# A change to a kernel

A Trainium2 kernel in Tile. Each change is traced through the code before it is run; then its result is given, and at the end why.

## The inputs

From the reference program:

~~~python
D_MODEL = 1024
BATCH = 1
SEQ = 1024
DEPTH = 1
D_SSM = 384
SSM_GROUP = 16
N_SSM_GROUPS = D_SSM // SSM_GROUP
SSM_STATE = 64
POOL_WINDOWS = (2, 4, 8, 16)
N_POOL_GROUPS = len(POOL_WINDOWS)
POOL_GROUP = 64
D_POOL = N_POOL_GROUPS * POOL_GROUP
MAX_WINDOW = max(POOL_WINDOWS)
SGU_HEADS = 6
SGU_HEAD_DIM = 64
D_SGU = SGU_HEADS * SGU_HEAD_DIM
CHUNK = 128
D_MIX = D_SSM + D_POOL + D_SGU
D_IN = D_SSM + D_POOL + 2 * D_SGU
D_FF = ((8 * D_MODEL // 3 + 255) // 256) * 256
EPS = 1e-6
kernel_name = "hybrid_s5_pool_sgu_trunk"
_first_inputs = setup_inputs
_narrow_inputs = setup_inputs
~~~

The reference program's inputs, by name, type and shape:

~~~text
x: float32 [1, 1024, 1024]
g_mix: float32 [1, 1024]
w_in: float32 [1, 1024, 1408]
A_re: float32 [1, 24, 64]
A_im: float32 [1, 24, 64]
log_dt: float32 [1, 24]
B_re: float32 [1, 24, 64, 16]
B_im: float32 [1, 24, 64, 16]
C_re: float32 [1, 24, 16, 64]
C_im: float32 [1, 24, 16, 64]
D_skip: float32 [1, 384]
w_glu: float32 [1, 384, 384]
b_glu: float32 [1, 384]
w_pool: float32 [1, 4, 64, 64]
pool_scale: float32 [1, 256]
sgu_ln_g: float32 [1, 384]
sgu_ln_b: float32 [1, 384]
w_spatial: float32 [1, 6, 128, 128]
b_spatial: float32 [1, 6, 128]
w_out: float32 [1, 1024, 1024]
g_ffn: float32 [1, 1024]
w_gate: float32 [1, 1024, 2816]
w_up: float32 [1, 1024, 2816]
w_down: float32 [1, 2816, 1024]
g_final: float32 [1024]
~~~

## The kernel

This version passes the check below. Lines that stand in the diff are not repeated here, as marked.

~~~python
import math
from contextlib import ExitStack
import numpy as np
import concourse.bass as bass
import concourse.tile as tile
from concourse import mybir
from concourse._compat import with_exitstack
F32 = mybir.dt.float32
F32R = mybir.dt.float32r
I32 = mybir.dt.int32
AF = mybir.ActivationFunctionType
ALU = mybir.AluOpType
PSUM = bass.MemoryType.PSUM
P = 128
D = 1024
NT = 1024
KD = D // P
DFF = 2816
NF = DFF // P
D_SSM = 384
G = 24
CH = 16
NS = 64
L = 8
EPS = 1e-6
WINDOWS = (2, 4, 8, 16)
@with_exitstack
def trunk(ctx: ExitStack, tc: tile.TileContext, A, O, dump=None):
    nc = tc.nc
    V, S, GP, PE, SY = nc.vector, nc.scalar, nc.gpsimd, nc.tensor, nc.sync
    mult, add, sub = ALU.mult, ALU.add, ALU.subtract
    def dbg(name, ap):
        if dump and name in O:
            SY.dma_start(O[name], ap)
# ... lines 35 to 53 stand in the diff
        vh = pool.tile(shape, F32, tag="rs_v", name="rs_v", bufs=2)
        V.tensor_single_scalar(bits, src.bitcast(I32), 1, ALU.logical_shift_right)
        V.tensor_scalar(bits, bits, -1, 0x5F3759DF, mult, add)
        eng.tensor_scalar(vh, src, -0.5, None, mult)
        y = bits.bitcast(F32)
        for it in range(3):
            eng.tensor_tensor(t, y, y, mult)
# ... lines 61 to 67 stand in the diff
    def exp_(dst, x, e):
        k, r, q, s1, s2 = sm("ek"), sm("er"), sm("eq"), sm("es1", I32), sm("es2", I32)
        e.tensor_scalar(x, x, -250.0, 100.0, ALU.max, ALU.min)
        e.tensor_scalar(k, x, 1.4426950408889634, 12582912.0, mult, add)
        e.tensor_scalar(k, k, 12582912.0, None, sub)
        e.scalar_tensor_tensor(r, k, -0.693359375, x, mult, add)
        e.scalar_tensor_tensor(r, k, 2.12194440e-4, r, mult, add)
        e.tensor_scalar(q, r, 1.9875691500e-4, None, mult)
        for c in (1.3981999507e-3, 8.3334519073e-3, 4.1665795894e-2, 1.6666665459e-1, 5.0000001201e-1, 1.0):
            e.scalar_tensor_tensor(q, q, c, r, add, mult)
        e.tensor_scalar(q, q, 1.0, None, add)
        e.tensor_scalar(r, k, -126.0, 127.0, ALU.max, ALU.min)
        e.tensor_tensor(k, k, r, sub)
        e.tensor_scalar(k, k, -126.0, 127.0, ALU.max, ALU.min)
        e.tensor_scalar(s1, r, 127.0, 8388608.0, add, mult)
        e.tensor_scalar(s2, k, 127.0, 8388608.0, add, mult)
        e.tensor_tensor(q, q, s1.bitcast(F32), mult)
        e.tensor_tensor(dst, q, s2.bitcast(F32), mult)
    def sincos(sn, cs, th, e):
        k, r, z, h, m, n, t, u = (sm(x) for x in ("sk", "sr", "sz", "sh", "smm", "snn", "st", "su"))
        RND = 12582912.0
        e.tensor_scalar(k, th, 2.0 / math.pi, RND, mult, add)
        e.tensor_scalar(k, k, RND, None, sub)
        e.scalar_tensor_tensor(r, k, -1.5703125, th, mult, add)
        e.scalar_tensor_tensor(r, k, -4.837512969970703125e-4, r, mult, add)
        e.scalar_tensor_tensor(r, k, -7.54978995489188216e-8, r, mult, add)
        e.tensor_tensor(z, r, r, mult)
        e.tensor_scalar(t, z, -1.9515295891e-4, 8.3321608736e-3, mult, add)
        e.tensor_tensor(t, t, z, mult)
        e.scalar_tensor_tensor(t, t, -1.6666654611e-1, z, add, mult)
        e.tensor_tensor(t, t, r, mult)
        e.tensor_tensor(r, t, r, add)
        e.tensor_scalar(u, z, 2.443315711809948e-5, -1.388731625493765e-3, mult, add)
        e.tensor_tensor(u, u, z, mult)
        e.scalar_tensor_tensor(u, u, 4.166664568298827e-2, z, add, mult)
        e.scalar_tensor_tensor(u, u, -0.5, z, add, mult)
        e.tensor_scalar(u, u, 1.0, None, add)
        e.tensor_scalar(h, k, 0.5, 0.25, mult, sub)
        e.tensor_scalar(h, h, RND, RND, add, sub)
        e.scalar_tensor_tensor(m, h, -2.0, k, mult, add)
        e.tensor_scalar(n, m, -1.0, 1.0, mult, add)
        e.tensor_scalar(t, h, 0.5, 0.25, mult, sub)
        e.tensor_scalar(t, t, RND, RND, add, sub)
        e.scalar_tensor_tensor(h, t, -2.0, h, mult, add)
        e.tensor_scalar(h, h, -2.0, 1.0, mult, add)
        e.tensor_tensor(n, n, h, mult)
        e.tensor_tensor(m, m, h, mult)
        e.tensor_tensor(sn, r, n, mult)
        e.tensor_tensor(t, u, m, mult)
        e.tensor_tensor(sn, sn, t, add)
        e.tensor_tensor(cs, u, n, mult)
        e.tensor_tensor(t, r, m, mult)
# ... lines 120 to 129 stand in the diff
        exp_(dt, ldt, e)
        e.tensor_tensor(th, a_im, dt, mult)
        e.tensor_tensor(mag, a_re, dt, mult)
        exp_(mag, mag, e)
        sincos(sn, cs, th, e)
        e.memset(pw_r[:, 0], 1.0)
        e.memset(pw_i[:, 0], 0.0)
        ar, ai = pw_r[:, 1], pw_i[:, 1]
        e.tensor_tensor(ar, mag, cs, mult)
        e.tensor_tensor(ai, mag, sn, mult)
        e.tensor_tensor(den, a_re, a_re, mult)
        e.tensor_tensor(t, a_im, a_im, mult)
        e.tensor_tensor(den, den, t, add)
        V.reciprocal(den, den)
        e.scalar_tensor_tensor(t, ar, -1.0, a_re, add, mult)
        e.tensor_tensor(u, ai, a_im, mult)
        e.tensor_tensor(t, t, u, add)
        e.tensor_tensor(f_re, t, den, mult)
        e.tensor_tensor(u, ai, a_re, mult)
        e.scalar_tensor_tensor(t, ar, -1.0, a_im, add, mult)
        e.tensor_tensor(u, u, t, sub)
        e.tensor_tensor(u, u, den, mult)
        e.tensor_scalar(f_ims, u, sgn, None, mult)
        t4, u4 = (const.tile([P, 4, G], F32, tag="pt_" + x, name="pt_" + x) for x in "tu")
        for m in (1, 2, 4):
            br = pw_r[:, m:m + 1, :].to_broadcast([P, m, G])
            bi = pw_i[:, m:m + 1, :].to_broadcast([P, m, G])
            sr, si = pw_r[:, 1:m + 1], pw_i[:, 1:m + 1]
            e.tensor_tensor(t4[:, :m], sr, br, mult)
            e.tensor_tensor(u4[:, :m], si, bi, mult)
            e.tensor_tensor(pw_r[:, m + 1:2 * m + 1], t4[:, :m], u4[:, :m], sub)
# ... lines 161 to 245 stand in the diff
            S.activation(xr, xr, AF.Square)
            GP.tensor_tensor(sqs, sqs, xr, add)
# ... lines 248 to 255 stand in the diff
    msq = const.tile([P, 8], F32, tag="msq", name="msq")
    V.tensor_scalar(msq, pq, 1.0 / D, EPS, mult, add)
# ... lines 258 to 266 stand in the diff
    zdram = dram.tile([D_SSM, 8, P], F32, name="zdram")
    zf = [slot([P, 8, P], F32, f"zf{m}") for m in range(3)]
    for m in range(3):
        for h in range(2):
            hs = slice(h * 512, (h + 1) * 512)
# ... lines 272 to 389 stand in the diff
    S.dma_start(wpr, A["wpool"])
    S.dma_start(pinv, A["pinv"])
    S.copy(wph[:, 0], wpr)
    GP.tensor_tensor(wph[:, 1], wpr, wph[:, 0], sub)
    yT = {}
    def yt(k, h):
        if (k, h) not in yT:
            yT[k, h] = slot([P, 2, 512], F32R, f"yT{k}_{h}")
# ... lines 398 to 407 stand in the diff
        else:
# ... lines 409 to 417 stand in the diff
        for h in range(2):
            hs = slice(h * 512, (h + 1) * 512)
            pz = px(f"pl{m}{h}")
            mm3(pz, wph[:, 0, m], wph[:, 1, m], ph[:, hs], pl[:, hs], True, True)
            y = yt(3 + m, h)
            S.mul(y[:, 0], pz, pscale[:, m:m + 1])
# ... lines 424 to 435 stand in the diff
        for i in range(3):
            V.tensor_tensor(gu[:, i * P:(i + 1) * P], gu[:, i * P:(i + 1) * P], mx[i][:, n], mult)
            PE.transpose(pt[:, i * P:(i + 1) * P], gu[:, i * P:(i + 1) * P], ident)
        h, c = n // 4, slice((n % 4) * P, (n % 4) * P + P)
        for i in range(3):
# ... lines 441 to 446 stand in the diff
    def load_wo(k, h):
        raw = pb.tile([P, 512], F32, tag="oraw", name=f"oraw{k}_{h}", bufs=2)
        SY.dma_start(raw, A["w_out"][k * P:(k + 1) * P, h * 512:(h + 1) * 512])
        w = pb.tile([P, 2, 512], F32R, tag="wo", name=f"wo{k}_{h}", bufs=6)
        S.copy(w[:, 0], raw)
        V.tensor_tensor(w[:, 1], raw, w[:, 0], sub)
        return w
    x1 = {}
    def x1v(n, h):
        t = x1[h, n // 2]
        return t[:, n % 2]
    def out_part(ks, first, after=None):
        for h in range(2):
# ... lines 460 to 466 stand in the diff
                for q, k in enumerate(ks):
                    y = yt(k, n // 4)
                    mm3(pz, y[:, 0, c], y[:, 1, c], w[k][:, 0], w[k][:, 1], q == 0, q == len(ks) - 1)
                V.tensor_tensor(x1v(n, h), pz, x1v(n, h), add)
# ... lines 471 to 530 stand in the diff
        SY.dma_start(raw[:, 0:384], A["w_glu"][k * P:(k + 1) * P])
        w = pb.tile([P, 2, 512], F32R, tag="wo", name=f"wg{k}", bufs=6)
        S.copy(w[:, 0, 0:384], raw[:, 0:384])
        V.tensor_tensor(w[:, 1, 0:384], raw[:, 0:384], w[:, 0, 0:384], sub)
        wg.append(w)
    for h in range(2):
        hs = slice(h * 512, (h + 1) * 512)
        for m in range(3):
# ... lines 539 to 553 stand in the diff
    def rms_tok(n, junk):
        ss = vec.tile([P, 2], F32, tag="ss2", name=f"ss{n}", bufs=3)
        r = vec.tile([P, 1], F32, tag="rr", name=f"rr{n}", bufs=3)
        for h in range(2):
            S.activation(junk[:, h], x1v(n, h), AF.Square, accum_out=ss[:, h:h + 1])
        V.tensor_tensor(ss[:, 0:1], ss[:, 0:1], ss[:, 1:2], add)
        V.tensor_scalar(ss[:, 0:1], ss[:, 0:1], 1.0 / D, EPS, mult, add)
        rsqrt(r, ss[:, 0:1], [P, 1], vec, V)
        return r
    def ffn_norm(n):
        hn = slot([P, 2, 512], F32, f"hn{n}")
        r = rms_tok(n, hn)
        for h in range(2):
            V.scalar_tensor_tensor(hn[:, h], x1v(n, h), r, gff[:, h], mult, mult)
        for h in range(2):
            pt = px(f"h2t{n}{h}")
            for q in range(4):
# ... lines 571 to 578 stand in the diff
    pc = ctx.enter_context(tc.tile_pool(name="pc", bufs=1, reuse_waits="tile"))
    psC = ctx.enter_context(tc.tile_pool(name="psC", bufs=1, space=PSUM, reuse_waits="tile"))
    def split_w(src, name):
        raw = pc.tile([P, 1024], F32, tag="raw", name="r" + name, bufs=3)
        SY.dma_start(raw, src)
        hi, lo = slot([P, 1024], F32R, "h" + name), slot([P, 1024], F32R, "l" + name)
        S.copy(hi, raw)
        V.tensor_tensor(lo, raw, hi, sub)
        return hi, lo
    def split_d(src, name):
        raw = pc.tile([P, 1024], F32, tag="raw", name="r" + name, bufs=3)
        SY.dma_start(raw, src)
        hi = pc.tile([P, 1024], F32R, tag="wd", name="h" + name, bufs=4)
        lo = pc.tile([P, 1024], F32R, tag="wd", name="l" + name, bufs=4)
        S.copy(hi, raw)
        V.tensor_tensor(lo, raw, hi, sub)
        return hi, lo
    act = {}
    def gate_up(f):
        w = [split_w(A["w_gu"][f, :, j], f"gu{f}_{j}") for j in range(2)]
        ah, al = slot([P, NT], F32R, f"ah{f}"), slot([P, NT], F32R, f"al{f}")
        act[f] = (ah, al)
        for h in range(2):
            hs = slice(h * 512, (h + 1) * 512)
            pz = [psC.tile([P, 512], F32, tag="pg", name=f"gu{f}{h}{j}", bufs=5) for j in range(2)]
            for j in range(2):
# ... lines 605 to 611 stand in the diff
            S.copy(ah[:, hs], t)
            V.tensor_tensor(al[:, hs], t, ah[:, hs], sub)
    gfin = None
    def down(fs, last):
        w = {f: split_d(A["w_down"][f * P:(f + 1) * P], f"d{f}") for f in fs}
        for n in range(8):
            c = slice(n * P, (n + 1) * P)
            for h in range(2):
                hs = slice(h * 512, (h + 1) * 512)
                pz = psC.tile([P, 512], F32, tag="pd", name=f"d{fs[0]}{n}{h}", bufs=3)
                for q, f in enumerate(fs):
                    ah, al = act[f]
                    mm3(pz, ah[:, c], al[:, c], w[f][0][:, hs], w[f][1][:, hs], q == 0, q == len(fs) - 1)
                V.tensor_tensor(x1v(n, h), pz, x1v(n, h), add)
            if last:
                o = slot([P, 2, 512], F32, f"o{n}")
                r = rms_tok(n, o)
                for h in range(2):
                    V.scalar_tensor_tensor(o[:, h], x1v(n, h), r, gfin[:, h], mult, mult)
                (SY if n % 2 else S).dma_start(O["out"][:, n], o)
    for f in range(NF):
        gate_up(f)
        if f >= 2 and f % 2 == 0:
            down([f - 2, f - 1], False)
    gfin = slot([P, 2, 512], F32, "gfin")
    SY.dma_start(gfin, A["g_final"])
    down([NF - 2, NF - 1], True)
def layout(i):
    f = np.float32
    a = {}
    x = np.asarray(i["x"], f)[0]
    a["xT"] = x.reshape(NT, KD, P).transpose(2, 1, 0)
    a["xtok"] = x.reshape(8, P, D).transpose(1, 0, 2)
    a["w_in"] = i["w_in"][0]
    a["w_out"] = i["w_out"][0]
    a["w_glu"] = i["w_glu"][0]
    wg = i["w_gate"][0].reshape(KD, P, NF, P).transpose(2, 1, 0, 3).reshape(NF, P, 1, KD * P)
    wu = i["w_up"][0].reshape(KD, P, NF, P).transpose(2, 1, 0, 3).reshape(NF, P, 1, KD * P)
    a["w_gu"] = np.concatenate([wg, wu], axis=2)
    a["w_down"] = i["w_down"][0]
    a["g_ffn"] = np.broadcast_to(i["g_ffn"][0].reshape(1, 2, 512), (P, 2, 512))
    a["g_final"] = np.broadcast_to(i["g_final"].reshape(1, 2, 512), (P, 2, 512))
    a["lngb"] = np.broadcast_to(np.stack([i["sgu_ln_g"][0], i["sgu_ln_b"][0]])[None], (P, 2, 384))
    a["wsT"] = i["w_spatial"][0].transpose(2, 0, 1)
    a["mask"] = np.triu(np.ones((P, P), f))
    a["ident"] = np.eye(P, dtype=f)
    pc = np.zeros((P, 32), f)
    pc[:, 0:8] = i["g_mix"][0].reshape(KD, P).T
    pc[:, 8:10] = i["pool_scale"][0].reshape(2, P).T
    pc[:, 10:13] = i["b_glu"][0].reshape(3, P).T
    pc[:, 13:19] = i["b_spatial"][0].T
# ... lines 663 to 668 stand in the diff
    for g in range(4):
        o = (g % 2) * 64
        wp[o:o + 64, g // 2, o:o + 64] = i["w_pool"][0][g]
    a["wpool"] = wp
    are, aim = i["A_re"][0].T, i["A_im"][0].T
    ldt = np.broadcast_to(i["log_dt"][0][None], (P, G))
    a["ssm"] = np.stack([np.concatenate([are, are]), np.concatenate([aim, aim]), ldt], axis=1)
    bre, bim = i["B_re"][0].transpose(1, 0, 2), i["B_im"][0].transpose(1, 0, 2)
    cre, cim = i["C_re"][0].transpose(2, 0, 1), i["C_im"][0].transpose(2, 0, 1)
    a["sB"] = np.stack([np.concatenate(z) for z in ((bre, bim), (bim, bre), (cre, cim), (cim, cre))], axis=1)
    a["dskip"] = np.broadcast_to(i["D_skip"][0].reshape(1, G, CH), (CH, G, CH))
    return {k: np.ascontiguousarray(v, dtype=f) for k, v in a.items()}
def unlayout(o):
    return np.ascontiguousarray(np.asarray(o).transpose(1, 0, 2).reshape(1, NT, D))
def kernel(**inputs):
    import concourse.bacc as _bacc
    from concourse.bass_utils import run_bass_kernel_spmd as _run
    nc = _bacc.Bacc("TRN2", target_bir_lowering=False, num_devices=1)
# ... lines 687 to 693 stand in the diff
~~~

## The check

Each version is built for the chip and then run in the instruction-level simulator with its race detector on. The run must end, and the outputs must be finite and agree with the reference within bounds. A version can fail by a data race, a semaphore race, a deadlock, NaN or inf, wrong values, a read of memory that it has not written, or a refusal by the build. The simulator fills memory that was never written with NaN and refuses most reads of bytes that still belong to an earlier tile. Tile gives a tile its slot at its first write; tiles of one tag take their slots in the order in which the code first writes them, while other ready work may be reordered; a deadlock over slots is found when the kernel is built.

## Change 1, to the kernel above

~~~diff
--- before.py
+++ after.py
@@ -35,19 +35,22 @@
     const = ctx.enter_context(tc.tile_pool(name="const", bufs=1))
     bigp = ctx.enter_context(tc.tile_pool(name="bigp", bufs=1))
     dram = ctx.enter_context(tc.tile_pool(name="dram", bufs=1, space=bass.MemoryType.DRAM))
-    s4 = ctx.enter_context(tc.tile_pool(name="s4", bufs=23))
+    s4 = ctx.enter_context(tc.tile_pool(name="s4", bufs=1))
     def slot(shape, dt, name):
-        return s4.tile(shape, dt, tag="s4", name=name)
+        return s4.tile(shape, dt, tag="s4", name=name, bufs=12)
+    def slot5(shape, dt, name):
+        return s4.tile(shape, dt, tag="s5", name=name, bufs=11)
     ident = const.tile([P, P], F32, tag="ident", name="ident")
     ones = const.tile([P, P], F32, tag="ones", name="ones")
     pcol = const.tile([P, 32], F32, tag="pcol", name="pcol")
     ssm = const.tile([P, 3, G], F32, tag="ssm", name="ssm")
     lngb = const.tile([P, 2, 384], F32, tag="lngb", name="lngb")
     S.dma_start(pcol, A["pcol"])
-    S.dma_start(ident, A["ident"])
     GP.memset(ones, 1.0)
+    warm = const.tile([P, 1], F32, tag="warm", name="warm")
+    S.activation(warm, ones[:, 0:1], AF.Square)
     g_mix, pscale, b_glu, bsp = pcol[:, 0:8], pcol[:, 8:10], pcol[:, 10:13], pcol[:, 13:19]
-    winv, sgn = pcol[:, 19:21], pcol[:, 21:22]
+    winv, sgn, nsgn = pcol[:, 19:21], pcol[:, 21:22], pcol[:, 22:23]
     def rsqrt(dst, src, shape, pool, eng):
         bits = pool.tile(shape, I32, tag="rs_i", name="rs_i", bufs=2)
         t = pool.tile(shape, F32, tag="rs_t", name="rs_t", bufs=2)
@@ -61,7 +64,6 @@
             eng.tensor_tensor(t, t, vh, mult)
             o = dst if it == 2 else y
             eng.scalar_tensor_tensor(o, t, 1.5, y, add, mult)
-    S.dma_start(ssm, A["ssm"])
     a_re, a_im, ldt = ssm[:, 0], ssm[:, 1], ssm[:, 2]
     def sm(name, dt=F32):
         return const.tile([P, G], dt, tag="sm_" + name, name="sm_" + name)
@@ -120,10 +122,12 @@
         e.tensor_tensor(cs, cs, t, sub)
     pw_r = const.tile([P, 9, G], F32, tag="pw_r", name="pw_r")
     pw_i = const.tile([P, 9, G], F32, tag="pw_i", name="pw_i")
-    pw_is = const.tile([P, 9, G], F32, tag="pw_is", name="pw_is")
+    pr_r = const.tile([P, 8, G], F32, tag="pr_r", name="pr_r")
+    pr_is = const.tile([P, 8, G], F32, tag="pr_is", name="pr_is")
     mag8 = sm("mag8")
     f_re, f_ims = sm("fre"), sm("fims")
-    e1c, e1s = sm("e1c"), sm("e1s")
+    ec = const.tile([P, 7, G], F32, tag="ec", name="ec")
+    es = const.tile([P, 7, G], F32, tag="es", name="es")
     def ssm_params(e):
         dt, mag, th = sm("dt"), sm("mag"), sm("th")
         sn, cs, t, u, den = sm("sn"), sm("cs"), sm("t1"), sm("t2"), sm("den")
@@ -161,85 +165,90 @@
             e.tensor_tensor(t4[:, :m], sr, bi, mult)
             e.tensor_tensor(u4[:, :m], si, br, mult)
             e.tensor_tensor(pw_i[:, m + 1:2 * m + 1], t4[:, :m], u4[:, :m], add)
-        e.tensor_scalar(pw_is, pw_i, sgn, None, mult)
+        for t in range(8):
+            e.tensor_copy(pr_r[:, t], pw_r[:, 7 - t])
+            e.tensor_scalar(pr_is[:, t], pw_i[:, 7 - t], sgn, None, mult)
         e.tensor_tensor(mag, mag, mag, mult)
         e.tensor_tensor(mag, mag, mag, mult)
         e.tensor_tensor(mag8, mag, mag, mult)
-        e.tensor_copy(e1c, cs)
-        e.tensor_copy(e1s, sn)
-        for _ in range(3):
-            csquare(e, e1c, e1s)
-    def csquare(e, c, s):
-        t, u = sm("q1"), sm("q2")
+        csquare(e, cs, sn, cs, sn)
+        csquare(e, cs, sn, cs, sn)
+        csquare(e, cs, sn, ec[:, 0], es[:, 0])
+        for q in range(6):
+            csquare(e, ec[:, q], es[:, q], ec[:, q + 1], es[:, q + 1])
+    def csquare(e, c, s, oc, os):
+        t, u, w = sm("q1"), sm("q2"), sm("q3")
         e.tensor_tensor(t, c, c, mult)
         e.tensor_tensor(u, s, s, mult)
-        e.tensor_tensor(s, c, s, mult)
-        e.tensor_scalar(s, s, 2.0, None, mult)
-        e.tensor_tensor(c, t, u, sub)
-        e.tensor_tensor(t, c, c, mult)
-        e.tensor_tensor(u, s, s, mult)
-        e.tensor_tensor(t, t, u, add)
-        e.tensor_scalar(t, t, -0.5, 1.5, mult, add)
-        e.tensor_tensor(c, c, t, mult)
-        e.tensor_tensor(s, s, t, mult)
+        e.scalar_tensor_tensor(w, c, 2.0, s, mult, mult)
+        e.tensor_tensor(t, t, u, sub)
+        e.tensor_tensor(u, t, t, mult)
+        e.tensor_tensor(os, w, w, mult)
+        e.tensor_tensor(u, u, os, add)
+        e.tensor_scalar(u, u, -0.5, 1.5, mult, add)
+        e.tensor_tensor(oc, t, u, mult)
+        e.tensor_tensor(os, w, u, mult)
     G8 = 8
-    def tables(e):
-        tc_, ts_ = [], []
-        tmp = slot([P, G8, 64], F32, "tb_tmp")
-        for i in range(3):
-            c, s = slot([P, G8, P], F32, f"tabc{i}"), slot([P, G8, P], F32, f"tabs{i}")
-            gs = slice(i * G8, (i + 1) * G8)
-            e.memset(c[:, :, 0:1], 1.0)
-            e.memset(s[:, :, 0:1], 0.0)
-            tc_.append(c)
-            ts_.append(s)
-        m = 1
-        while m < P:
-            for i in range(3):
-                gs = slice(i * G8, (i + 1) * G8)
-                c, s = tc_[i], ts_[i]
-                bc = e1c[:, gs].unsqueeze(2).to_broadcast([P, G8, m])
-                bs = e1s[:, gs].unsqueeze(2).to_broadcast([P, G8, m])
-                o = slice(m, 2 * m)
-                e.tensor_tensor(c[:, :, o], c[:, :, 0:m], bc, mult)
-                e.tensor_tensor(tmp[:, :, 0:m], s[:, :, 0:m], bs, mult)
-                e.tensor_tensor(c[:, :, o], c[:, :, o], tmp[:, :, 0:m], sub)
-                e.tensor_tensor(s[:, :, o], s[:, :, 0:m], bc, mult)
-                e.tensor_tensor(tmp[:, :, 0:m], c[:, :, 0:m], bs, mult)
-                e.tensor_tensor(s[:, :, o], s[:, :, o], tmp[:, :, 0:m], add)
-            csquare(e, e1c, e1s)
-            m *= 2
-        for i in range(3):
-            e.tensor_scalar(ts_[i], ts_[i], sgn, -1.0, mult, mult)
-        return tc_, ts_
-    xhl = bigp.tile([P, 2, KD, NT], F32R, tag="big", name="xhl")
+    def tables(i):
+        c, s = slot5([P, G8, P], F32, f"tabc{i}"), slot5([P, G8, P], F32, f"tabs{i}")
+        tb = slot5([P, 2, G8, 64], F32, f"tbt{i}")
+        tmp, tmp2 = tb[:, 0], tb[:, 1]
+        gs = slice(i * G8, (i + 1) * G8)
+        GP.memset(c[:, :, 0:1], 1.0)
+        GP.memset(s[:, :, 0:1], 0.0)
+        for q in range(7):
+            m = 1 << q
+            bc = ec[:, q, gs].unsqueeze(2).to_broadcast([P, G8, m])
+            bs = es[:, q, gs].unsqueeze(2).to_broadcast([P, G8, m])
+            o = slice(m, 2 * m)
+            V.tensor_tensor(c[:, :, o], c[:, :, 0:m], bc, mult)
+            V.tensor_tensor(tmp[:, :, 0:m], s[:, :, 0:m], bs, mult)
+            V.tensor_tensor(c[:, :, o], c[:, :, o], tmp[:, :, 0:m], sub)
+            GP.tensor_tensor(s[:, :, o], s[:, :, 0:m], bc, mult)
+            GP.tensor_tensor(tmp2[:, :, 0:m], c[:, :, 0:m], bs, mult)
+            GP.tensor_tensor(s[:, :, o], s[:, :, o], tmp2[:, :, 0:m], add)
+        S.mul(s, s, nsgn)
+        return c, s
+    xhl = [bigp.tile([P, 2, KD // 2, NT], F32R, tag=f"big{i}", name=f"xhl{i}") for i in range(2)]
+    def xs(hl, k, c):
+        return xhl[k // 4][:, hl, k % 4, c]
     psA = ExitStack()
     ps = psA.enter_context(tc.tile_pool(name="ps", bufs=1, space=PSUM))
     def pm(name, shape=(P, 512)):
-        return ps.tile(list(shape), F32, tag="pm", name=name, bufs=5)
+        return ps.tile(list(shape), F32, tag="pm", name=name, bufs=4)
+    def py(name, shape=(P, 512)):
+        return ps.tile(list(shape), F32, tag="py", name=name, bufs=2)
     def px(name, shape=(P, 512)):
-        return ps.tile(list(shape), F32, tag="px", name=name, bufs=3)
+        return ps.tile(list(shape), F32, tag="px", name=name, bufs=2)
     scA = ExitStack()
     pa = scA.enter_context(tc.tile_pool(name="pa", bufs=1))
     def mm3(out, lh, ll, rh, rl, start, stop):
         PE.matmul(out, lh, rh, start=start, stop=False)
         PE.matmul(out, lh, rl, start=False, stop=False)
         PE.matmul(out, ll, rh, start=False, stop=stop)
-    def load_w(k, c0, n):
-        raw = pa.tile([P, 384], F32, tag="wraw", name=f"wraw{c0}_{k}", bufs=4)
+    def load_w(k, c0, n, e):
+        raw = pa.tile([P, 384], F32, tag="wraw", name=f"wraw{c0}_{k}", bufs=3)
         SY.dma_start(raw[:, :n], A["w_in"][k * P:(k + 1) * P, c0:c0 + n])
         w = pa.tile([P, 2, 384], F32R, tag="w3", name=f"w{c0}_{k}", bufs=8)
         S.copy(w[:, 0, :n], raw[:, :n])
-        GP.tensor_tensor(w[:, 1, :n], raw[:, :n], w[:, 0, :n], sub)
+        e.tensor_tensor(w[:, 1, :n], raw[:, :n], w[:, 0, :n], sub)
         return w
-    zap = [(pm if i < 5 else px)(f"za{i}") for i in range(6)]
+    zap = [(pm if i < 4 else px)(f"za{i}") for i in range(6)]
     sqs = slot([P, NT], F32, "sqs")
+    wt = [slot5([P, G8, P], F32, f"wt{i}") for i in range(3)]
+    par = slot5([P, 2, G, CH], F32, "parB")
+    btmp = slot5([P, 2, G, CH], F32, "btmp")
+    wp, wq = slot5([P, G8, L, CH], F32, "wp"), slot5([P, G8, L, CH], F32, "wq")
     for k in range(KD):
         xr = slot([P, NT], F32, f"xr{k}")
         SY.dma_start(xr, A["xT"][:, k])
-        w = load_w(k, 0, 384)
-        S.activation(xhl[:, 0, k], xr, AF.Copy, scale=g_mix[:, k:k + 1])
-        V.scalar_tensor_tensor(xhl[:, 1, k], xr, g_mix[:, k:k + 1], xhl[:, 0, k], mult, sub)
+        w = load_w(k, 0, 384, V)
+        if k == 0:
+            S.dma_start(ssm, A["ssm"])
+            S.dma_start(ident, A["ident"])
+            S.dma_start(par, A["sB"][:, 0:2])
+        S.activation(xs(0, k, slice(0, NT)), xr, AF.Copy, scale=g_mix[:, k:k + 1])
+        V.scalar_tensor_tensor(xs(1, k, slice(0, NT)), xr, g_mix[:, k:k + 1], xs(0, k, slice(0, NT)), mult, sub)
         if k == 0:
             S.activation(sqs, xr, AF.Square)
         else:
@@ -248,8 +257,8 @@
         for m in range(3):
             for h in range(2):
                 ms, hs = slice(m * P, (m + 1) * P), slice(h * 512, (h + 1) * 512)
-                mm3(zap[m * 2 + h], w[:, 0, ms], w[:, 1, ms], xhl[:, 0, k, hs], xhl[:, 1, k, hs], k == 0, k == KD - 1)
-    pq = px("ssq", (P, 8))
+                mm3(zap[m * 2 + h], w[:, 0, ms], w[:, 1, ms], xs(0, k, hs), xs(1, k, hs), k == 0, k == KD - 1)
+    pq = py("ssq", (P, 8))
     for n in range(8):
         PE.matmul(pq[:, n:n + 1], sqs[:, n * P:(n + 1) * P], ones[:, 0:1], start=True, stop=True)
     rstd = const.tile([P, 8], F32, tag="rstd", name="rstd")
@@ -258,9 +267,9 @@
     rsqrt(rstd, msq, [P, 8], const, V)
     rsb = slot([P, NT], F32, "rsb")
     for hb in range(2):
-        pr = px(f"rsb{hb}")
+        pr = py(f"rsb{hb}")
         for s in range(4):
-            dg = pa.tile([P, P], F32, tag="dg", name=f"dg{hb}{s}", bufs=2)
+            dg = pa.tile([P, P], F32, tag="dg", name=f"dg{hb}{s}", bufs=1)
             V.tensor_scalar(dg, ident, rstd[:, hb * 4 + s:hb * 4 + s + 1], None, mult)
             PE.matmul(pr[:, s * P:(s + 1) * P], ones, dg, start=True, stop=True)
         S.copy(rsb[:, hb * 512:(hb + 1) * 512], pr)
@@ -272,118 +281,116 @@
             o = zf[m].rearrange("p s j -> p j s")[:, h * 64:(h + 1) * 64]
             V.tensor_tensor(o, zap[m * 2 + h].rearrange("p (j s) -> p j s", s=8), rsb[:, hs].rearrange("p (j s) -> p j s", s=8), mult)
         SY.dma_start(zdram[m * P:(m + 1) * P], zf[m])
-    us = []
-    for i in range(3):
-        u = slot([P, G8, P], F32, f"u{i}")
-        for s in range(8):
-            src = zdram[i * P:(i + 1) * P, s].rearrange("(g c) j -> c g j", c=CH)
-            (SY if s % 2 else S).dma_start(u[s * CH:(s + 1) * CH], src)
-        us.append(u)
     ssm_params(V)
-    par = slot([P, 2, G, CH], F32, "parB")
-    S.dma_start(par, A["sB"][:, 0:2])
     bq = const.tile([P, 2, G, CH], F32, tag="bq", name="bq")
-    btmp = slot([P, 2, G, CH], F32, "btmp")
     def bcc(a):
         return a.unsqueeze(2).to_broadcast([P, G, CH])
-    e = GP
+    e = V
     e.tensor_tensor(bq[:, 0], par[:, 0], bcc(f_re), mult)
     e.tensor_tensor(btmp[:, 0], par[:, 1], bcc(f_ims), mult)
     e.tensor_tensor(bq[:, 0], bq[:, 0], btmp[:, 0], add)
     e.tensor_tensor(bq[:, 1], par[:, 1], bcc(f_re), mult)
     e.tensor_tensor(btmp[:, 1], par[:, 0], bcc(f_ims), mult)
     e.tensor_tensor(bq[:, 1], bq[:, 1], btmp[:, 1], sub)
-    wt = []
     for i in range(3):
-        wp, wq = slot([P, G8, L, CH], F32, f"wp{i}"), slot([P, G8, L, CH], F32, f"wq{i}")
         gs = slice(i * G8, (i + 1) * G8)
-        for s in range(L):
-            def bp(t):
-                return t[:, 7 - s, gs].unsqueeze(2).to_broadcast([P, G8, CH])
-            e.tensor_tensor(wp[:, :, s], bq[:, 0, gs], bp(pw_r), mult)
-            e.tensor_tensor(wq[:, :, s], bq[:, 1, gs], bp(pw_is), mult)
-        e.tensor_tensor(wp, wp, wq, add)
-        w = slot([P, G8, P], F32, f"wt{i}")
+        def bb(t):
+            return t[:, gs].unsqueeze(2).to_broadcast([P, G8, L, CH])
+        def bw(t):
+            return t[:, 0:8, gs].rearrange("p t g -> p g t").unsqueeze(3).to_broadcast([P, G8, L, CH])
+        V.tensor_tensor(wp, bb(bq[:, 0]), bw(pr_r), mult)
+        V.tensor_tensor(wq, bb(bq[:, 1]), bw(pr_is), mult)
+        V.tensor_tensor(wp, wp, wq, add)
         for q in range(2):
-            pw = px(f"wtr{i}{q}")
+            pw = py(f"wtr{i}{q}")
             for g in range(4):
                 PE.transpose(pw[:, g * P:(g + 1) * P], wp[:, q * 4 + g].rearrange("p s c -> p (s c)"), ident)
-            S.copy(w[:, q * 4:q * 4 + 4], pw.rearrange("p (g m) -> p g m", g=4))
-        wt.append(w)
-    tabc, tabs = tables(GP)
+            S.copy(wt[i][:, q * 4:q * 4 + 4], pw.rearrange("p (g m) -> p g m", g=4))
+    def load_u(i, slot5=slot5):
+        u = slot5([P, G8, P], F32, f"u{i}")
+        for s in range(8):
+            src = zdram[i * P:(i + 1) * P, s].rearrange("(g c) j -> c g j", c=CH)
+            (SY if s % 2 else S).dma_start(u[s * CH:(s + 1) * CH], src)
+        return u
+    wb = [load_w(k, 384, 256, GP) for k in range(KD)]
+    ub = [slot([P, NT], F32, f"ub{m}") for m in range(2)]
+    for m in range(2):
+        for h in range(2):
+            pz = pm(f"zb{m}{h}")
+            for k in range(KD):
+                ms, hs = slice(m * P, (m + 1) * P), slice(h * 512, (h + 1) * 512)
+                mm3(pz, wb[k][:, 0, ms], wb[k][:, 1, ms], xs(0, k, hs), xs(1, k, hs), k == 0, k == KD - 1)
+            V.tensor_tensor(ub[m][:, hs], pz, rsb[:, hs], mult)
+    def swap(dst, src):
+        SY.dma_start(dst[0:64], src[64:128])
+        S.dma_start(dst[64:128], src[0:64])
+    def scan_block(i):
+        u = load_u(i)
+        tc_, ts_ = tables(i)
+        h = slot5([P, G8, P], F32, f"h{i}")
+        hs = slot5([P, G8, P], F32, f"hs{i}")
+        GP.memset(h[:, :, 0:1], 0.0)
+        for q in range(2):
+            pxx = py(f"x{i}{q}")
+            for g in range(4):
+                gl = q * 4 + g
+                PE.matmul(pxx[:, g * P:(g + 1) * P], wt[i][:, gl], u[:, gl], start=True, stop=True)
+            S.copy(h[:, q * 4:q * 4 + 4, 1:], pxx.rearrange("p (g m) -> p g m", g=4)[:, :, 0:P - 1])
+        swap(hs, h)
+        V.tensor_tensor(h, h, tc_, mult)
+        V.tensor_tensor(hs, hs, ts_, mult)
+        V.tensor_tensor(h, h, hs, add)
+        for g in range(G8):
+            gg = i * G8 + g
+            V.tensor_tensor_scan(h[:, g], mag8[:, gg:gg + 1].to_broadcast([P, P]), h[:, g], 0.0, mult, add)
+        swap(hs, h)
+        V.tensor_tensor(h, h, tc_, mult)
+        V.tensor_tensor(hs, hs, ts_, mult)
+        V.tensor_tensor(h, h, hs, sub)
+        return h
     wsr = slot([P, 6, P], F32, "wsr")
-    msk = pa.tile([P, P], F32, tag="dg", name="msk", bufs=2)
+    msk = pa.tile([P, P], F32, tag="dg", name="msk", bufs=1)
     S.dma_start(msk, A["mask"])
     S.dma_start(wsr, A["wsT"])
     wsh, wsl = slot([P, 6, P], F32R, "wsh"), slot([P, 6, P], F32R, "wsl")
     GP.tensor_tensor(wsr, wsr, msk.unsqueeze(1).to_broadcast([P, 6, P]), mult)
     S.copy(wsh, wsr)
     GP.tensor_tensor(wsl, wsr, wsh, sub)
-    wb = [load_w(k, 384, 256) for k in range(KD)]
-    ub = [slot([P, NT], F32, f"ub{m}") for m in range(2)]
-    for m in range(2):
-        for h in range(2):
-            pz = pm(f"zb{m}{h}")
-            for k in range(KD):
-                ms, hs = slice(m * P, (m + 1) * P), slice(h * 512, (h + 1) * 512)
-                mm3(pz, wb[k][:, 0, ms], wb[k][:, 1, ms], xhl[:, 0, k, hs], xhl[:, 1, k, hs], k == 0, k == KD - 1)
-            V.tensor_tensor(ub[m][:, hs], pz, rsb[:, hs], mult)
-    def swap(dst, src):
-        SY.dma_start(dst[0:64], src[64:128])
-        S.dma_start(dst[64:128], src[0:64])
-    def scan_block(i, u):
-        h = slot([P, G8, P], F32, f"h{i}")
-        hs = slot([P, G8, P], F32, f"hs{i}")
-        GP.memset(h[:, :, 0:1], 0.0)
-        for q in range(2):
-            pxx = px(f"x{i}{q}")
-            for g in range(4):
-                gl = q * 4 + g
-                PE.matmul(pxx[:, g * P:(g + 1) * P], wt[i][:, gl], u[:, gl], start=True, stop=True)
-            S.copy(h[:, q * 4:q * 4 + 4, 1:], pxx.rearrange("p (g m) -> p g m", g=4)[:, :, 0:P - 1])
-        swap(hs, h)
-        V.tensor_tensor(h, h, tabc[i], mult)
-        V.tensor_tensor(hs, hs, tabs[i], mult)
-        V.tensor_tensor(h, h, hs, add)
-        for g in range(G8):
-            gg = i * G8 + g
-            V.tensor_tensor_scan(h[:, g], mag8[:, gg:gg + 1].to_broadcast([P, P]), h[:, g], 0.0, mult, add)
-        swap(hs, h)
-        V.tensor_tensor(h, h, tabc[i], mult)
-        V.tensor_tensor(hs, hs, tabs[i], mult)
-        V.tensor_tensor(h, h, hs, sub)
-        return h
-    hs_ = [scan_block(i, us[i]) for i in range(3)]
     S.dma_start(lngb, A["lngb"])
-    wv = [load_w(k, 1024, 384) for k in range(KD)]
+    wv = [load_w(k, 1024, 384, GP) for k in range(KD)]
     st6 = const.tile([P, 8, 6], F32, tag="st6", name="st6")
     mv = const.tile([P, 8, 2], F32, tag="mv", name="mv")
-    vh = [slot([P, 8, P], F32R, f"vh{i}") for i in range(3)]
-    vl = [slot([P, 8, P], F32R, f"vl{i}") for i in range(3)]
-    for n in range(8):
-        pz = pm(f"zv{n}")
-        c = slice(n * P, (n + 1) * P)
-        for k in range(KD):
-            mm3(pz[:, 0:384], xhl[:, 0, k, c], xhl[:, 1, k, c], wv[k][:, 0], wv[k][:, 1], k == 0, k == KD - 1)
-        v = pa.tile([P, 384], F32, tag="vt", name=f"vt{n}", bufs=2)
-        lrs = const.tile([P, 1], F32, tag="lrs", name=f"lrs{n}", bufs=2)
-        S.activation(v, pz[:, 0:384], AF.Gelu_apprx_tanh, scale=rstd[:, n:n + 1])
-        V.bn_stats(st6[:, n], v)
-        V.bn_aggr(mv[:, n], st6[:, n])
-        V.tensor_scalar(lrs, mv[:, n, 1:2], EPS, None, add)
-        rsqrt(lrs, lrs, [P, 1], const, V)
-        V.tensor_scalar(v, v, mv[:, n, 0:1], lrs, sub, mult)
-        GP.tensor_tensor(v, v, lngb[:, 0], mult)
-        GP.tensor_tensor(v, v, lngb[:, 1], add)
-        for i in range(3):
-            S.copy(vh[i][:, n], v[:, i * P:(i + 1) * P])
-            V.tensor_tensor(vl[i][:, n], v[:, i * P:(i + 1) * P], vh[i][:, n], sub)
+    lrs = const.tile([P, 8], F32, tag="lrs", name="lrs")
     mx = [slot([P, 8, P], F32, f"mx{i}") for i in range(3)]
-    for h in range(6):
-        pz = px(f"sp{h}")
-        c = slice((h % 2) * 64, (h % 2) * 64 + 64)
-        mm3(pz, wsh[:, h], wsl[:, h], vh[h // 2][:, :, c], vl[h // 2][:, :, c], True, True)
-        S.activation(mx[h // 2][:, :, c], pz.rearrange("p (n d) -> p n d", n=8), AF.Identity, bias=bsp[:, h:h + 1])
+    hs_ = []
+    for b in range(2):
+        vt = [slot([P, 2, 384], F32, f"vt{b}{i}") for i in range(2)]
+        for n in range(4 * b, 4 * b + 4):
+            pz = pm(f"zv{n}")
+            c = slice(n * P, (n + 1) * P)
+            for k in range(KD):
+                mm3(pz[:, 0:384], xs(0, k, c), xs(1, k, c), wv[k][:, 0], wv[k][:, 1], k == 0, k == KD - 1)
+            v = vt[n // 2 % 2][:, n % 2]
+            S.activation(v, pz[:, 0:384], AF.Gelu_apprx_tanh, scale=rstd[:, n:n + 1])
+            V.bn_stats(st6[:, n], v)
+            V.bn_aggr(mv[:, n], st6[:, n])
+        bs = slice(4 * b, 4 * b + 4)
+        V.tensor_scalar(lrs[:, bs], mv[:, bs, 1], EPS, None, add)
+        rsqrt(lrs[:, bs], lrs[:, bs], [P, 4], const, V)
+        vhl = [slot([P, 2, 4, P], F32R, f"vhl{b}{i}") for i in range(3)]
+        for n in range(4 * b, 4 * b + 4):
+            v = vt[n // 2 % 2][:, n % 2]
+            V.scalar_tensor_tensor(v, v, mv[:, n, 0:1], lngb[:, 0], sub, mult)
+            V.scalar_tensor_tensor(v, v, lrs[:, n:n + 1], lngb[:, 1], mult, add)
+            for i in range(3):
+                S.copy(vhl[i][:, 0, n % 4], v[:, i * P:(i + 1) * P])
+                V.tensor_tensor(vhl[i][:, 1, n % 4], v[:, i * P:(i + 1) * P], vhl[i][:, 0, n % 4], sub)
+        for h in range(6):
+            pz = px(f"sp{h}{b}")
+            c = slice((h % 2) * 64, (h % 2) * 64 + 64)
+            mm3(pz[:, 0:256], wsh[:, h], wsl[:, h], vhl[h // 2][:, 0, :, c], vhl[h // 2][:, 1, :, c], True, True)
+            S.activation(mx[h // 2][:, bs, c], pz[:, 0:256].rearrange("p (n d) -> p n d", n=4), AF.Identity, bias=bsp[:, h:h + 1])
+        hs_.append(scan_block(b))
     wpr = pa.tile([P, 2, P], F32, tag="wpr", name="wpr")
     wph = pa.tile([P, 2, 2, P], F32R, tag="wph", name="wph")
     pinv = pa.tile([P, 2, 16], F32, tag="pinv", name="pinv")
@@ -398,10 +405,10 @@
         return yT[k, h]
     def shifted_sum(e, dst, src, d, p0):
         e.tensor_tensor(dst[p0:, d:], src[p0:, d:], src[p0:, 0:NT - d], add)
-        e.tensor_copy(dst[p0:, 0:d], src[p0:, 0:d])
+        V.tensor_copy(dst[p0:, 0:d], src[p0:, 0:d])
     def pool_mix(m):
-        e = GP
         w1, w2 = slot([P, NT], F32, f"pw1_{m}"), slot([P, NT], F32, f"pw2_{m}")
+        e = GP if m else V
         shifted_sum(e, w1, ub[m], 1, 0)
         if m == 0:
             shifted_sum(e, w2, w1, 2, 64)
@@ -409,9 +416,9 @@
             shifted_sum(e, w2, w1, 2, 0)
             shifted_sum(e, w1, w2, 4, 0)
             shifted_sum(e, w2, w1, 8, 64)
-        e.tensor_copy(w2[0:64], w1[0:64])
-        e.tensor_tensor(w2[:, 0:16], w2[:, 0:16], pinv[:, m], mult)
-        V.scalar_tensor_tensor(w2, w2, winv[:, m:m + 1], ub[m], mult, sub)
+        for p, w in ((slice(0, 64), w1), (slice(64, P), w2)):
+            V.tensor_tensor(w[p, 0:16], w[p, 0:16], pinv[p, m], mult)
+            V.scalar_tensor_tensor(w2[p], w[p], winv[p, m:m + 1], ub[m][p], mult, sub)
         ph, pl = slot([P, NT], F32R, f"ph{m}"), slot([P, NT], F32R, f"pl{m}")
         S.copy(ph, w2)
         GP.tensor_tensor(pl, w2, ph, sub)
@@ -424,12 +431,12 @@
             V.scalar_tensor_tensor(y[:, 1], pz, pscale[:, m:m + 1], y[:, 0], mult, sub)
     pool_mix(0)
     pool_mix(1)
-    wu = [load_w(k, 640, 384) for k in range(KD)]
+    wu = [load_w(k, 640, 384, GP) for k in range(KD)]
     for n in range(8):
         pz = pm(f"zu{n}")
         c = slice(n * P, (n + 1) * P)
         for k in range(KD):
-            mm3(pz[:, 0:384], xhl[:, 0, k, c], xhl[:, 1, k, c], wu[k][:, 0], wu[k][:, 1], k == 0, k == KD - 1)
+            mm3(pz[:, 0:384], xs(0, k, c), xs(1, k, c), wu[k][:, 0], wu[k][:, 1], k == 0, k == KD - 1)
         gu = pa.tile([P, 384], F32, tag="vt", name=f"gu{n}", bufs=2)
         S.activation(gu, pz[:, 0:384], AF.Gelu_apprx_tanh, scale=rstd[:, n:n + 1])
         pt = px(f"yc{n}", (P, 384))
@@ -441,6 +448,7 @@
             y = yt(5 + i, h)
             S.copy(y[:, 0, c], pt[:, i * P:(i + 1) * P])
             V.tensor_tensor(y[:, 1, c], pt[:, i * P:(i + 1) * P], y[:, 0, c], sub)
+    hs_.append(scan_block(2))
     scA.close()
     scB = ExitStack()
     pb = scB.enter_context(tc.tile_pool(name="pb", bufs=1, reuse_waits="tile"))
@@ -460,7 +468,7 @@
             w = {k: load_wo(k, h) for k in ks}
             for n in range(8):
                 if first and n % 2 == 0:
-                    x1[h, n // 2] = slot([P, 2, 512], F32, f"x1_{h}_{n // 2}")
+                    x1[h, n // 2] = slot5([P, 2, 512], F32, f"x1_{h}_{n // 2}")
                     SY.dma_start(x1[h, n // 2], A["xtok"][:, n:n + 2, h * 512:(h + 1) * 512])
                 pz = pm(f"wo{h}{n}{int(first)}")
                 c = slice((n % 4) * P, (n % 4) * P + P)
@@ -471,60 +479,60 @@
                 if after and h == 1:
                     after(n)
     out_part([3, 4, 5, 6, 7], True)
-    bigS = bigp.tile([P, 16384], F32, tag="big", name="bigS")
+    bigS = bigp.tile([P, 8192], F32, tag="big0", name="bigS")
     vv = bigS[:, 0:3456].rearrange("p (g t c) -> p g t c", g=G, t=9)
     tt = bigS[:, 3456:6528].rearrange("p (g m) -> p g m", g=G)
-    kall = bigS[0:CH, 6528:9600].rearrange("p (g m) -> p g m", g=G)
-    yg = bigS[:, 9600:12672].rearrange("p (i s c) -> p i s c", i=3, s=8)
-    parc = bigS[:, 12672:13440].rearrange("p (a g c) -> p a g c", a=2, g=G)
-    dsk = bigS[0:CH, 13440:13824].rearrange("p (g c) -> p g c", g=G)
+    vq = bigS[:, 6528:6528 + 1152].rearrange("p (g t c) -> p g t c", g=G8, t=9)
+    kall = bigS[0:CH, 6528:6528 + 1536].rearrange("p (g m) -> p g m", g=G // 2)
+    parc = slot([P, 2, G, CH], F32, "parC")
+    dsk = slot([CH, G, CH], F32, "dsk")
     S.dma_start(parc, A["sB"][:, 2:4])
     S.dma_start(dsk, A["dskip"])
     GP.tensor_scalar(parc[:, 0], parc[:, 0], sgn, -1.0, mult, mult)
     for i in range(3):
         gs = slice(i * G8, (i + 1) * G8)
-        vq = slot([P, G8, 4, CH], F32, f"vq{i}")
-        for t in range(9):
-            def bp(a):
-                return a[:, t, gs].unsqueeze(2).to_broadcast([P, G8, CH])
-            GP.tensor_tensor(vv[:, gs, t], parc[:, 0, gs], bp(pw_r), mult)
-            GP.tensor_tensor(vq[:, :, t % 4], parc[:, 1, gs], bp(pw_i), mult)
-            GP.tensor_tensor(vv[:, gs, t], vv[:, gs, t], vq[:, :, t % 4], sub)
+        def bc(t):
+            return t[:, gs].unsqueeze(2).to_broadcast([P, G8, 9, CH])
+        def bw(t):
+            return t[:, :, gs].rearrange("p t g -> p g t").unsqueeze(3).to_broadcast([P, G8, 9, CH])
+        GP.tensor_tensor(vv[:, gs], bc(parc[:, 0]), bw(pw_r), mult)
+        V.tensor_tensor(vq, bc(parc[:, 1]), bw(pw_i), mult)
+        V.tensor_tensor(vv[:, gs], vv[:, gs], vq, sub)
     GP.memset(tt, 0.0)
     GP.tensor_tensor(dsk, dsk, ident[0:CH, 0:CH].unsqueeze(1).to_broadcast([CH, G, CH]), mult)
-    for q in range(6):
-        pk = px(f"k{q}")
-        for g in range(4):
-            gg = q * 4 + g
-            PE.matmul(pk[0:CH, g * P:(g + 1) * P], bq[:, 0, gg], vv[:, gg, 0:8].rearrange("p t c -> p (t c)"), start=True, stop=True)
-        S.copy(kall[:, q * 4:q * 4 + 4], pk[0:CH].rearrange("p (g m) -> p g m", g=4))
-    GP.tensor_tensor(kall[:, :, 0:CH], kall[:, :, 0:CH], dsk, add)
-    for s in range(8):
-        (SY if s % 2 else S).dma_start(tt[s * CH:(s + 1) * CH, :, s * CH:], kall[:, :, 0:P - s * CH])
-    gh, gl_ = [], []
+    for hf in range(2):
+        for q in range(3):
+            pk = py(f"k{hf}{q}")
+            for g in range(4):
+                gg = hf * 12 + q * 4 + g
+                PE.matmul(pk[0:CH, g * P:(g + 1) * P], bq[:, 0, gg], vv[:, gg, 0:8].rearrange("p t c -> p (t c)"), start=True, stop=True)
+            S.copy(kall[:, q * 4:q * 4 + 4], pk[0:CH].rearrange("p (g m) -> p g m", g=4))
+        GP.tensor_tensor(kall[:, :, 0:CH], kall[:, :, 0:CH], dsk[:, hf * 12:hf * 12 + 12], add)
+        for s in range(8):
+            (SY if s % 2 else S).dma_start(tt[s * CH:(s + 1) * CH, hf * 12:hf * 12 + 12, s * CH:], kall[:, :, 0:P - s * CH])
+    gT = bigp.tile([P, 3, 2, NT], F32R, tag="big1", name="gT")
     for i in range(3):
+        u = load_u(i, slot)
+        yg = slot([P, 8, P], F32, f"yg{i}")
         for q in range(2):
-            py = px(f"y{i}{q}")
+            pyy = py(f"y{i}{q}")
             for g in range(4):
                 g8 = q * 4 + g
                 gg = i * G8 + g8
-                o = py[:, g * P:(g + 1) * P]
-                PE.matmul(o, us[i][:, g8], tt[:, gg], start=True, stop=False)
+                o = pyy[:, g * P:(g + 1) * P]
+                PE.matmul(o, u[:, g8], tt[:, gg], start=True, stop=False)
                 PE.matmul(o, hs_[i][:, g8], vv[:, gg, 1:9].rearrange("p t c -> p (t c)"), start=False, stop=True)
-            ov = yg[:, i].rearrange("p s (g c) -> p g s c", c=CH)[:, q * 4:q * 4 + 4]
-            S.activation(ov, py.rearrange("p (g s c) -> p g s c", g=4, s=8), AF.Gelu_apprx_tanh)
-        h_, l_ = slot([P, NT], F32R, f"gh{i}"), slot([P, NT], F32R, f"gl{i}")
+            ov = yg.rearrange("p s (g c) -> p g s c", c=CH)[:, q * 4:q * 4 + 4]
+            S.activation(ov, pyy.rearrange("p (g s c) -> p g s c", g=4, s=8), AF.Gelu_apprx_tanh)
         for q in range(2):
             pt = px(f"gt{i}{q}")
             for s in range(4):
-                PE.transpose(pt[:, s * P:(s + 1) * P], yg[:, i, q * 4 + s], ident)
+                PE.transpose(pt[:, s * P:(s + 1) * P], yg[:, q * 4 + s], ident)
             pv = pt.rearrange("p (s j) -> p s j", s=4)
-            hv = h_.rearrange("p (j s) -> p s j", s=8)[:, q * 4:q * 4 + 4]
-            lv = l_.rearrange("p (j s) -> p s j", s=8)[:, q * 4:q * 4 + 4]
+            hv = gT[:, i, 0].rearrange("p (j s) -> p s j", s=8)[:, q * 4:q * 4 + 4]
+            lv = gT[:, i, 1].rearrange("p (j s) -> p s j", s=8)[:, q * 4:q * 4 + 4]
             S.copy(hv, pv)
             V.tensor_tensor(lv, pv, hv, sub)
-        gh.append(h_)
-        gl_.append(l_)
     wg = []
     for k in range(3):
         raw = pb.tile([P, 512], F32, tag="oraw", name=f"graw{k}", bufs=2)
@@ -539,15 +547,15 @@
             pz = px(f"glu{h}{m}")
             ms = slice(m * P, (m + 1) * P)
             for k in range(3):
-                mm3(pz, wg[k][:, 0, ms], wg[k][:, 1, ms], gh[k][:, hs], gl_[k][:, hs], k == 0, k == 2)
+                mm3(pz, wg[k][:, 0, ms], wg[k][:, 1, ms], gT[:, k, 0, hs], gT[:, k, 1, hs], k == 0, k == 2)
             t = slot([P, 2, 512], F32, f"glt{h}{m}")
             S.activation(t[:, 0], pz, AF.Sigmoid, bias=b_glu[:, m:m + 1])
-            GP.tensor_tensor(t[:, 1], gh[m][:, hs], gl_[m][:, hs], add)
+            GP.tensor_tensor(t[:, 1], gT[:, m, 0, hs], gT[:, m, 1, hs], add)
             V.tensor_tensor(t[:, 0], t[:, 0], t[:, 1], mult)
             y = yt(m, h)
             S.copy(y[:, 0], t[:, 0])
             V.tensor_tensor(y[:, 1], t[:, 0], y[:, 0], sub)
-    h2T = bigp.tile([P, 2, KD, NT], F32R, tag="big", name="h2T")
+    h2T = [bigp.tile([P, 2, KD // 2, NT], F32R, tag=f"big{i}", name=f"h2T{i}") for i in range(2)]
     gff = slot([P, 2, 512], F32, "gff")
     SY.dma_start(gff, A["g_ffn"])
     vec = const
@@ -571,8 +579,8 @@
                 PE.transpose(pt[:, q * P:(q + 1) * P], hn[:, h, q * P:(q + 1) * P], ident)
             c = slice(n * P, (n + 1) * P)
             pv = pt.rearrange("p (k t) -> p k t", k=4)
-            S.copy(h2T[:, 0, h * 4:h * 4 + 4, c], pv)
-            V.tensor_tensor(h2T[:, 1, h * 4:h * 4 + 4, c], pv, h2T[:, 0, h * 4:h * 4 + 4, c], sub)
+            S.copy(h2T[h][:, 0, :, c], pv)
+            V.tensor_tensor(h2T[h][:, 1, :, c], pv, h2T[h][:, 0, :, c], sub)
     out_part([0, 1, 2], False, after=ffn_norm)
     scB.close()
     psA.close()
@@ -605,7 +613,7 @@
                 hi, lo = w[j]
                 for k in range(KD):
                     ks = slice(k * P, (k + 1) * P)
-                    mm3(pz[j], hi[:, ks], lo[:, ks], h2T[:, 0, k, hs], h2T[:, 1, k, hs], k == 0, k == KD - 1)
+                    mm3(pz[j], hi[:, ks], lo[:, ks], h2T[k // 4][:, 0, k % 4, hs], h2T[k // 4][:, 1, k % 4, hs], k == 0, k == KD - 1)
             t = pc.tile([P, 512], F32, tag="silu", name=f"si{f}{h}", bufs=2)
             S.activation(t, pz[0], AF.Silu)
             V.tensor_tensor(t, t, pz[1], mult)
@@ -663,6 +671,7 @@
     w = np.repeat(np.array(WINDOWS, f), 64).reshape(2, P).T
     pc[:, 19:21] = 1.0 / w
     pc[:64, 21], pc[64:, 21] = -1.0, 1.0
+    pc[:64, 22], pc[64:, 22] = 1.0, -1.0
     a["pcol"] = pc
     a["pinv"] = (w[:, :, None] / np.minimum(np.arange(1, 17)[None, None], w[:, :, None])).astype(f)
     wp = np.zeros((P, 2, P), f)
@@ -687,7 +696,7 @@
     arrays = layout({k: np.asarray(v) for k, v in inputs.items()})
     A = {k: nc.dram_tensor(f"in_{k}", v.shape, mybir.dt.from_np(v.dtype), kind="ExternalInput").ap() for k, v in arrays.items()}
     O = {"out": nc.dram_tensor("out_0_dram", (P, 8, D), F32, kind="ExternalOutput").ap()}
-    with tile.TileContext(nc) as tc:
+    with tile.TileContext(nc, schedule_with_timeline_sim=True) as tc:
         trunk(tc, A, O)
     r = _run(nc, [{f"in_{k}": v for k, v in arrays.items()}], core_ids=[0])
     return unlayout(r.results[0]["out_0_dram"])
~~~

### Trace

1. Hunks in order:
 - `s4` with 23 slots becomes tag `s4` with 12 and tag `s5` with 11. `ident` and `ssm` loads move, and `warm` and `nsgn` are new.
 - `pw_is` gives way to `pr_r`, `pr_is`. `e1c`, `e1s` become `ec`, `es`, and `csquare` gets outputs.
 - `tables` becomes per block, split over V and GP. `xhl` splits into tags `big0`, `big1`.
 - PSUM tags become `pm` 4, `py` 2, `px` 2. `wraw` has 3 slots and `dg` 1. `load_w` takes an engine.
 - `wp`/`wq` use whole-block products. `u` is loaded twice, the layer norm runs in two batches, and the scan blocks are spread out.
 - `pool_mix` works per half. `x1` moves to `s5`. `bigS` is halved, `vq` and `kall` share columns, and `gT` and `h2T` use the big tags.
 - `pc[:, 22]` is added, and the scheduler gets a flag.

2. Space. Both slot tags hold at most 4096 bytes: `tbt` is 2·8·64·4 = 4096 and `vhl` is 2·4·128·4 = 4096. So 23·4096 = 94208 is unchanged, and the two big tags are 2·32768 = 65536, also unchanged.
 Const, rounding small tiles to 32 bytes: `ident`, `ones`, `pcol`, `ssm`, `lngb` 4512; 27 `sm` tiles 2592; `pw_*` 1728; `pr_*` 1536; `ec`, `es` 1344; `pt_*` 768; `bq` 3072; small tiles 768. Sum 16320.
 `pa`: `wraw` 4608, `w3` 24576, `dg` 512, `vt` 3072, `wpr` 1024, `wph` 2048, `pinv` 128, together 35968.
 The total is 212032. The Trainium skill's SBUF page gives about 208 KiB usable, 212992. By the same sum the earlier version is 212160, so the new one is 128 bytes smaller. It fits. PSUM is 4+2+2 = 8 banks.

3. Tag `s5`. First writes: `par`, `btmp`, `wp`, `wq`, `wt0..2` (7), then `u0`, `tabc0`, `tabs0`, `tbt0` (11). `h0` and `hs0` take slots of `par` and `btmp`, last read by the `bq` work. Block 1 starts with `h0`, `wt1`, `wt2` live plus six new: 9. Block 2 starts with `h0`, `h1`, `wt2` plus six: 9. Then `x1` adds 8 to `h0..h2`, exactly 11. The late `u` uses `load_u(i, slot)`, so it takes nothing here. Closed.

4. Tag `s4`, layer norm. Live in batch 0: `ub0`, `ub1`, `wsh`, `wsl`, two `vt`, three `vhl`, three `mx` = 12. `rsb` ends with the `ub` products and `wsr` with `wsl`. Batch 1's `vt` wait for the last `V.tensor_tensor(vhl[i][:, 1, n % 4]...)`, which needs only `vhl` already held. Its `vhl` wait for batch 0's `mm3`, which need only `px` banks. No cycle.

5. Pool mix: `ub0`, `ub1`, three `mx`, `pw1_0`, `pw2_0`, `ph0`, `pl0`, `yT3_0`, `yT3_1` = 11. The second mix has `ub1`, three `mx`, two `yT3`, two `pw`, `ph1`, `pl1`, two `yT4` = 12 even with nothing freed early.

6. The gate loop: can `yT` starve? At n=3: three `mx`, four `yT` of the pool, `yT5_0`, `yT6_0`, `yT7_0` = 10. At n=4 `yT5_1` and `yT6_1` make 12, and `yT7_1` is the thirteenth. It needs an `mx` slot, and every `mx[i][:, n]` is read until n=7.
 Follow the other work with that `S.copy` held. `yc4` keeps one `px` bank. `gu5` is multiplied and transposed into `yc5`, the second bank, so `gu5` is released. `gu6` took `gu4`'s `vt` slot and `gu7` takes `gu5`'s. Both multiplications by `mx` need no `px` bank. `zu5..zu7` fit in four `pm` banks. After `gu7` times `mx0` that slot frees and `yT7_1` proceeds. A legal order exists, provided the scheduler moves ready work past the held copy, which the stated rule allows. There is no slack: one fewer `vt` or `px` buffer would close the cycle.

7. Later `s4`: ten `yT` plus `parC` and `dsk` = 12 during the first `out_part`, which itself takes only `s5`. `u0` waits for released `yT`, fine. In the FFN, `gate_up(2)` holds six `act` and four weight tiles, 10. Then `down([0, 1])` uses `wd` and frees four. Closed.

8. Values of the rotation. In `csquare(e, cs, sn, cs, sn)`, `w` is 2cs before `os` is overwritten, and `t` holds c²−s² before `oc`. Three squarings reach the eighth power in `ec[:, 0]`, and each further q doubles, as the old loop did with m. `t` is rebound by `for t in range(8)` only after its last use as a tile. `nsgn` is 1/−1, the old `sgn` times −1.

9. `tables`: GP reads `c[:, :, 0:m]` while V writes `m:2m`, disjoint. The next trip's read of the new columns is a tile dependency that Tile tracks. `tmp` and `tmp2` are separate halves.

10. `wp`: `bb` has steps (16, 0, 1), `bw` (1, 24, 0), and the output is g, t, c. That is three free dimensions, fitting the three 3-D patterns the Trainium skill's DVE operands page names. `pr_r[:, t]` is power 7−t, the old index. `vv` with nine powers is the same form.

11. Layer norm: (v−mean)·g, then times `lrs` plus b, equals the old order. `mv[:, bs, 1]` is [P,4] and matches `lrs[:, bs]`. `pz[:, 0:256]` is 4 chunks of 64, written to `mx[:, bs, c]`.

12. `pool_mix`: for m=0, `w1` is window 2 and `w2[64:]` window 4; for m=1, 8 and 16. For m=0 `w2[0:64]` is first written by the `scalar_tensor_tensor` of the lower half, before `S.copy(ph, w2)`. Inputs in each half start at 0 or both at 64, so the cross-quadrant hang does not arise.

13. `bigS`: `vq` is 6528 to 7680, `kall` 6528 to 8064, inside 8192. Does `kall` overwrite `vq` early? Both are views of one tile, so the write waits for the last `vq` read. The second `hf` waits for the first half's DMAs the same way. Each `tt` half gets 12 groups. `h2T[0]` waits for `bigS`, `h2T[1]` for `gT`. Feature block h·4+q lands in `h2T[h]`, read as `k // 4`, `k % 4`.

14. Names: inner `py` became `pyy`, so the function is not shadowed. Groups sharing a `py` bank each finish before the next start, so clearing bits harms no open sum. `ssm` and `ident` are loaded at k=0, before `ssm_params` and `dg`.

15. No fault was found. The riskiest new access is the first write of `yT7_1`. What closes it is `V.tensor_tensor(gu[:, i * P:(i + 1) * P], ... mx[i][:, n], mult)` reaching n=7 without a `px` bank. The remaining doubt is a deadlock there, if the scheduler does not bypass the held copy. The forecast is a pass.

Verdict before the run: it passes the check (chance of passing: 77 in 100).

### Result

The version passed the check.

## Why change 1 passed

A near version deadlocked:

~~~text
DeadlockException: Deadlock detected!
Tile parC_2372 (needed by I-2374, InstDMACopy from kernel.py::489) is waiting for a slot of tag 's5' of pool 's4' (bufs=11); all of that tag's slots are held by h0_1188, h1_1473, h2_1996, x1_0_0_2058, x1_0_1_2094, x1_0_2_2130, x1_0_3_2166, x1_1_0_2227, x1_1_1_2263, x1_1_2_2299, x1_1_3_2335.
Tile wo0_1_2801 (needed by I-2802, InstTensorCopy from kernel.py::459) is waiting for a slot of tag 'wo' of pool 'pb' (bufs=6); all of that tag's slots are held by wg0_2577, wg1_2582, wg2_2587, wo0_0_2698, wo1_0_2703, wo2_0_2708.
[cut]
~~~

From that version to this one:

~~~diff
--- before.py
+++ after.py
@@ -307,5 +307,5 @@
                 PE.transpose(pw[:, g * P:(g + 1) * P], wp[:, q * 4 + g].rearrange("p s c -> p (s c)"), ident)
             S.copy(wt[i][:, q * 4:q * 4 + 4], pw.rearrange("p (g m) -> p g m", g=4))
-    def load_u(i):
+    def load_u(i, slot5=slot5):
         u = slot5([P, G8, P], F32, f"u{i}")
         for s in range(8):
@@ -485,6 +485,6 @@
     vq = bigS[:, 6528:6528 + 1152].rearrange("p (g t c) -> p g t c", g=G8, t=9)
     kall = bigS[0:CH, 6528:6528 + 1536].rearrange("p (g m) -> p g m", g=G // 2)
-    parc = slot5([P, 2, G, CH], F32, "parC")
-    dsk = slot5([CH, G, CH], F32, "dsk")
+    parc = slot([P, 2, G, CH], F32, "parC")
+    dsk = slot([CH, G, CH], F32, "dsk")
     S.dma_start(parc, A["sB"][:, 2:4])
     S.dma_start(dsk, A["dskip"])
@@ -513,6 +513,6 @@
     gT = bigp.tile([P, 3, 2, NT], F32R, tag="big1", name="gT")
     for i in range(3):
-        u = load_u(i)
-        yg = slot5([P, 8, P], F32, f"yg{i}")
+        u = load_u(i, slot)
+        yg = slot([P, 8, P], F32, f"yg{i}")
         for q in range(2):
             pyy = py(f"y{i}{q}")
~~~

The place that separates the two versions is tag `s5` after `scan_block(2)`. `h0`, `h1`, `h2` plus eight `x1` tiles fill all 11 slots. The `x1` tiles live until the last `down`. Each `h` is last read by `PE.matmul(o, hs_[i][:, g8], vv[...])`, and `vv` is built from `parc`.

In the near version `parc = slot5(...)` asks for a twelfth slot. The message shows `parC_2372` waiting while exactly those eleven tiles hold the tag. No `h` can go before `parC` is written, so the wait closes on itself. The second line, `wo0_1_2801` waiting on `wo`, is likely a consequence: the later stage stalls with it.

The passing version writes `parc = slot(...)`, `dsk = slot(...)`, `load_u(i, slot)` and `yg = slot(...)`. In `s4` the ten `yT` tiles of the first `out_part` plus `parC` and `dsk` make 12, and the `yT` slots free as that part is consumed. Moving only `parC` and `dsk` would likely still block at `u0`, since each matmul that reads `h0` is ordered behind the one into the same `o` that reads `u` (not run).

The deciding rule, that a tile waits for a slot of its own tag until a holder is released, comes from the message and the check's text. The near version produced no program.

On a chip. No chip run of this version is shown, and a pass in the simulator leaves that open.

The trace in hindsight. The forecast was right. Steps 3 and 7 decided it: step 3 counts `s5` at "exactly 11" and notes that the late `u` takes nothing there, and step 7 counts ten `yT` plus `parC` and `dsk` at 12. The near message confirms the eleven holders. Recounted: 212032 bytes, 128 less than before, and thirteen `s4` requests at `yT7_1`. Step 6 rested on the stated reordering of ready work; the pass settles that the build found no deadlock there. Its remark about one fewer `vt` or `px` buffer is not run. Step 15 put the greatest risk at `yT7_1`, while the near version broke in `s5`, a place the trace had closed correctly.

To carry over. When one slot tag is split into two, count each tag's long-lived holders at its fullest point. Then check that every further tile of that tag can take the slot of a holder whose last reader does not depend on that tile.
